# A change to a kernel

A Trainium2 kernel in Tile. Each change is traced through the code before it is run; then its result is given, and at the end why.

## The inputs

From the reference program:

~~~python
D_MODEL = 2048
BATCH = 1
SEQ = 256
DEPTH = 1
HEAD_DIM = 64
N_HEADS_TOTAL = D_MODEL // HEAD_DIM
N_HEADS_A = N_HEADS_TOTAL // 4
N_KV_A = N_HEADS_A // 4
N_HEADS_B = N_HEADS_TOTAL // 4
N_HEADS_C = N_HEADS_TOTAL // 2
BLOCK = 128
WINDOW_A = 128
DILATED_PAIRS = ((128, 1), (512, 4), (2048, 16))
N_BUCKETS = 32
T5_MAX_DIST = 2048
D_FF = 256 * (-(-(8 * D_MODEL // 3) // 256))
CONV_WIDTH = 3
EPS = 1e-6
NEG_INF = -1e30
A_Q = N_HEADS_A * HEAD_DIM
A_KV = N_KV_A * HEAD_DIM
B_W = N_HEADS_B * HEAD_DIM
C_W = N_HEADS_C * HEAD_DIM
IN_WIDTH = A_Q + 2 * A_KV + 3 * B_W + 3 * C_W
MIX_WIDTH = A_Q + B_W + C_W
DEPTH_2 = 2
GRID_W = 64
CTX_LEN = 256
N_MIXERS = 2
N_POOL_LAYERS = (DEPTH_2 + N_MIXERS - 1) // N_MIXERS
N_MLA_LAYERS = DEPTH_2 // N_MIXERS
POOL_WIDTH = D_MODEL
POOL_GROUPS = 4
POOL_GROUP_DIM = POOL_WIDTH // POOL_GROUPS
POOL_WINDOWS = (2, 4, 8, 16)
MLA_HEADS = 16
Q_LORA_RANK = 512
KV_LORA_RANK = 512
QK_NOPE_DIM = 128
QK_ROPE_DIM = 64
V_HEAD_DIM = 128
def setup_inputs(seed=0):
    out = dict(first_inputs(seed))
    for name, value in second_inputs(seed + 1).items():
        if name != "x":
            out[name + "_2"] = value
    return out
def setup_inputs(seed=0):
    import zlib
    import numpy as np
    out = dict(_drawn_inputs(seed))
    spreads = {}
    factors = {'a_q_gain': 6.169,
     'a_k_gain': 7.846,
     'a_sinks': 40.955,
     'c_q_gain': 4.794,
     'c_k_gain': 5.183,
     'mix_out_gain': 3.412,
     'ffn_norm': 4.783,
     'conv_b': 4.823,
     'ada_b_2': 35.284,
     'pool_b_grp_2': 64.0,
     'mla_q_norm_2': 34.713,
     'ctx_2': 2.82,
     'pre_norm_2': 5.004,
     'post_norm_2': 8.0,
     'pool_scale_2': 8.0,
     'mla_kv_norm_2': 8.0}
    for name, (base, spread) in spreads.items():
        noise = np.random.default_rng([zlib.crc32(name.encode()), seed]).standard_normal(out[name].shape)
        drawn = base * np.exp(spread * noise) if base else spread * noise
        out[name] = __import__('jax').numpy.asarray(drawn.astype(out[name].dtype))
    for name, factor in factors.items():
        out[name] = (out[name] * factor).astype(out[name].dtype)
    return out
~~~

## The kernel

This version passes the check below. Parts that the changes do not touch are left out, as marked.

~~~python
import math
from collections import deque
from contextlib import ExitStack
import numpy as np
import concourse.bass as bass
import concourse.tile as tile
from concourse import mybir
from concourse._compat import with_exitstack
F32 = mybir.dt.float32
F32R = mybir.dt.float32r
AF = mybir.ActivationFunctionType
ALU = mybir.AluOpType
AX = mybir.AxisListType
PSUM = bass.MemoryType.PSUM
P = 128
S = 256
D = 2048
KD = D // P
HD = 64
# ... lines 20 to 45 left out
NVEC = -(-_n // P) * P
NVT = NVEC // P
class Weights:
    RAW, SPL = 5, 3
    LEAD, SLEAD = 4, 2
    def __init__(self, nc, pool, units):
        self.nc, self.pool, self.units = nc, pool, units
        self.raw, self.hi, self.lo = {}, {}, {}
        self.i = 0
        self.loaded = 0
        self.split = 0
    def _load(self, u):
        key, src, ab, kind = self.units[u]
        t = self.pool.tile([P, 1024], F32, tag="wraw", name=f"wr{u}", bufs=self.RAW)
        n = ab[0] * ab[1]
        self.raw[u] = t
        if len(src.shape) == 4:
            dst = t[:, :n].rearrange("p (a h b) -> p a h b", a=src.shape[1], h=src.shape[2])
            for i in range(src.shape[1]):
                self.nc.sync.dma_start(dst[:, i], src[:, i])
        else:
            self.nc.sync.dma_start(t[:, :n].rearrange("p (a b) -> p a b", a=ab[0]), src)
    def _split(self, u):
        key, src, ab, kind = self.units[u]
        if kind != "split":
            return
        n = ab[0] * ab[1]
        hi = self.pool.tile([P, 1024], F32R, tag="whi", name=f"wh{u}", bufs=self.SPL)
        lo = self.pool.tile([P, 1024], F32R, tag="wlo", name=f"wl{u}", bufs=self.SPL)
        raw = self.raw[u]
# ... lines 76 to 94 stand in the diff
        u = self.i
        k, src, ab, kind = self.units[u]
        assert k == key, (k, key)
        self.i += 1
        self._ahead(u)
        n = ab[0] * ab[1]
        def v(t):
            return t[:, :n].rearrange("p (a b) -> p a b", a=ab[0])
        if kind == "split":
            r = v(self.hi.pop(u)), v(self.lo.pop(u))
            self.raw.pop(u)
            return r
        return v(self.raw.pop(u))
class Pipe:
    def __init__(self, every=1):
        self.queue, self.active, self.done, self.every = deque(), [], False, every
    def run(self):
        t = 0
        while self.queue or self.active or not self.done:
            for it in self.active:
                f = it[0][it[1]]
                it[1] += 1
                if f is not None:
                    f()
            self.active = [it for it in self.active if it[1] < len(it[0])]
            if self.queue and t % self.every == 0:
                item = self.queue.popleft()
                self.active.append([item, 1])
                if item[0] is not None:
                    item[0]()
            t += 1
            yield
class Kernel:
    def __init__(self, ctx, tc, io, out):
        self.ctx, self.tc, self.nc, self.io, self.out = ctx, tc, tc.nc, io, out
# ... lines 130 to 135 stand in the diff
        return (stack or self.ctx).enter_context(self.tc.tile_pool(name=name, reuse_waits="tile", **kw))
    def name(self, s):
        self.uid += 1
        return f"{s}_{self.uid}"
    def bank(self, b):
        return self.psum.tile([P, 512], F32, tag=f"b{b}", name=self.name(f"b{b}"))
    def vec(self, name, i):
        o = VOFF[name] + i
        return self.cols[:, o : o + 1]
    def work(self, tag, shape, dt=F32, bufs=2):
        return self.wk.tile([P] + list(shape), dt, tag=tag, name=self.name(tag), bufs=bufs)
    def transpose(self, out, in_):
        self.nc.tensor.transpose(out, in_, self.ident)
    def rstd(self, r, n):
        g = self.nc.gpsimd
        g.tensor_scalar(r, r, 1.0 / n, EPS, op0=ALU.mult, op1=ALU.add)
        e = self.nhalf
        if len(r.shape) == 3:
            e = e[:, : r.shape[1] * r.shape[2]].rearrange("p (a b) -> p a b", a=r.shape[1])
        else:
            e = e[:, : r.shape[1]]
        g.tensor_tensor(r, r, e, op=ALU.pow)
    def later(self, gen):
        self.bg.append(gen)
        return gen
    def steps(self, n=1):
        for _ in range(n):
            for g in list(self.bg):
                try:
                    next(g)
                except StopIteration:
                    self.bg.remove(g)
    def tick(self, n=1):
        while (self.W.peek() or ("",))[0] == "ada":
            self.ada_unit()
        self.steps(n)
    def finish(self, *gens):
        while any(g in self.bg for g in gens) if gens else self.bg:
            self.steps()
    def xs(self, bank, xh, xl, wh, wl, first, last):
        mm = self.nc.tensor.matmul
# ... lines 177 to 190 stand in the diff
            hi = dst(kt)[0]
            if shift is None:
                nc.scalar.activation(hi, ps[:, :S], AF.Copy, scale=gain(kt))
            else:
                nc.scalar.activation(hi, ps[:, :S], AF.Identity, scale=gain(kt), bias=shift(kt))
        for ps, kt in zip(parts, kts):
            hi, lo = dst(kt)
            if shift is None:
                nc.vector.scalar_tensor_tensor(lo, ps[:, :S], gain(kt), hi.bitcast(F32), op0=ALU.mult, op1=ALU.subtract)
            else:
                t = self.work("tsh", [256], bufs=2)
                nc.vector.tensor_scalar(t, ps[:, :S], gain(kt), shift(kt), op0=ALU.mult, op1=ALU.add)
                nc.vector.tensor_sub(lo, t, hi.bitcast(F32))
    def setup(self):
        nc, io = self.nc, self.io
        self.cp = self.pool("const")
        self.psum = self.pool("psum", space=PSUM)
        self.big = self.pool("big")
        self.wp = self.pool("weights")
        cp = self.cp
# ... lines 211 to 216 stand in the diff
        self.maskB = self.cst[:, 384:768]
        self.sel = self.cst[:, 768:770]
        self.nhalf = cp.tile([P, 32], F32, name="nhalf")
        nc.gpsimd.memset(self.nhalf, -0.5)
        self.cT = cp.tile([P, KD, 32], F32, name="cT")
        nc.gpsimd.memset(self.cT, 0.0)
        self.cols = cp.tile([P, NVEC], F32, name="cols")
        self.adaC = cp.tile([P, 2, 48, 2], F32, name="adaC")
        self.wka = self.pool("wka")
        self.ssq = self.wka.tile([P, 2, 4], F32, name="ssq")
        self.junk = self.wka.tile([P, 512], F32, name="junk")
# ... lines 228 to 251 stand in the diff
        _, l, cg, q = key
        w = self.W.next(key)
        if q == 0:
            self.ada_ps = self.bank(7)
        for j in range(4):
            nc.tensor.matmul(
                self.ada_ps[32 * j : 32 * j + 32, :256], self.cT[:, 4 * q + j, :], w[:, j, :], start=q == 0, stop=q == 3
            )
        if q == 3:
            self.later(self.ada_cols(l, cg, self.ada_ps))
    def ada_cols(self, l, cg, ps):
        nc = self.nc
# ... lines 264 to 269 stand in the diff
        t = self.wka.tile([P, 2, 2], F32, tag="adat", name=self.name("adat"), bufs=2)
        nc.vector.tensor_reduce(
            t, pt[:, :256].rearrange("p (b q r) -> p b r q", b=2, q=4)[:, :, 0:2, :], axis=AX.X, op=ALU.add
        )
        o = VOFF["ada_b"] + 48 * l + 2 * cg
        nc.vector.tensor_tensor(
            self.adaC[:, l, 2 * cg : 2 * cg + 2, :], t, self.cols[:, o : o + 2].unsqueeze(2).to_broadcast([P, 2, 2]), op=ALU.add
# ... lines 277 to 298 stand in the diff
        self.nc.gpsimd.dma_start(dst, ap)
    def mixing(self):
        nc, io, W = self.nc, self.io, self.W
        mm = nc.tensor.matmul
        st = ExitStack()
        xv = io["x"].rearrange("(t p) d -> p t d", p=P)
        xt = self.x0
# ... lines 306 to 333 stand in the diff
        self.hankel(H_C, 8, 16)
        self.hankel(H_A, 0, 8)
        gq = ap.tile([P, 2], F32, name="gq")
        nc.vector.tensor_scalar(gq[:, 0:1], self.vec("cq", 0), 0.125, None, op0=ALU.mult)
        nc.vector.tensor_scalar(gq[:, 1:2], self.vec("aq", 0), 0.125, None, op0=ALU.mult)
        nsink = ap.tile([P, 8], F32, name="nsink")
        nc.gpsimd.dma_start(nsink, io["a_sinks"].partition_broadcast(P))
        nc.gpsimd.tensor_scalar(nsink, nsink, -1.0, None, op0=ALU.mult)
        def hd(ap_):
            return ap_.rearrange("p (h d) -> p h d", d=HD)
        def head_rstd(ss, n):
            g = nc.gpsimd
            for tt in range(2):
                v = ss[:, tt, :n]
                g.tensor_scalar(v, v, r2[:, tt : tt + 1], EPS, op0=ALU.mult, op1=ALU.add)
                g.tensor_tensor(v, v, self.nhalf[:, :n], op=ALU.pow)
                g.tensor_scalar(v, v, r0[:, tt : tt + 1], None, op0=ALU.mult)
        def chunk_T(banks, gain, scale, dst):
            qn = self.work("qn", [2, 512], bufs=1)
            ids, bk = banks
            if gain is not None:
                sq = self.work("sq", [2, 512], bufs=1)
                ss = self.work("qss", [2, 8])
                for tt in range(2):
                    nc.scalar.activation(sq[:, tt, :], bk[tt], AF.Square)
                yield
                for tt in range(2):
                    nc.vector.tensor_reduce(ss[:, tt, :], hd(sq[:, tt, :]), axis=AX.X, op=ALU.add)
                head_rstd(ss, 8)
                yield
                yield
                for tt in range(2):
                    nc.vector.tensor_tensor(
                        hd(qn[:, tt, :]), hd(bk[tt]), ss[:, tt, :].unsqueeze(2).to_broadcast([P, 8, HD]), op=ALU.mult
                    )
            else:
                for tt in range(2):
                    nc.scalar.activation(qn[:, tt, :], bk[tt], AF.Copy, scale=r0[:, tt : tt + 1])
            yield
            pts = [self.bank(i) for i in ids]
            for i, pt in enumerate(pts):
                for b in range(2):
                    for tt in range(2):
                        c = (2 * i + b) * P
                        self.transpose(pt[:, b * S + tt * P : b * S + tt * P + P], qn[:, tt, c : c + P])
            yield
            for i, pt in enumerate(pts):
                o = dst[:, 2 * i : 2 * i + 2, :]
                nc.scalar.activation(
                    o, pt.rearrange("p (b t) -> p b t", b=2), AF.Copy, scale=gain if gain is not None else scale
                )
# ... lines 385 to 391 left out
        def soft_items(nheads, kT_of, qT, v_of, H, y_of, y0, sink, after):
            sh = {}
            def item(h):
# ... lines 395 to 397 left out
                parts = ((1, 0, 256), (0, 256, 128))
# ... lines 399 to 431 left out
                def s4():
                    pt = st_["pt"] = self.bank(5)
# ... lines 434 to 439 left out
                    nc.vector.tensor_copy(pT, st_["pt"][:, :384])
# ... lines 441 to 516 left out
        def norm_mix(y, w, k0):
            n = w // P
            ss = self.work("mss", [2, 2], bufs=1)
# ... lines 520 to 531 left out
            for k in range(k0, k0 + n, 2):
                st_ = {}
                def s4(k=k, st_=st_):
                    pt = st_["pt"] = self.bank(5)
                    for c in range(2):
                        for tt in range(2):
                            self.transpose(
                                pt[:, c * S + tt * P : c * S + tt * P + P], y[:, tt, (k - k0 + c) * P : (k - k0 + c + 1) * P]
                            )
                def s5(k=k, st_=st_):
                    self.split_T(
                        [st_["pt"][:, :S], st_["pt"][:, S:]], [k, k + 1], lambda kt: self.vec("mix", kt),
                        lambda kt: (self.T[:, kt, 0, 1, :], self.T[:, kt, 1, 1, :]),
                    )
                    ready.update((k, k + 1))
                items.append([None] * 4 + [s4, s5])
            pipe.queue.extendleft(reversed(items))
        def qkv(nm):
            return (
                ap.tile([P, 4, S], F32, tag="qT", name=nm + "qT", bufs=2),
# ... lines 552 to 574 stand in the diff
            pipe.queue.extend(items)
        yC = ap.tile([P, 2, 1024], F32, tag="yC", name="yC")
# ... lines 577 to 583 stand in the diff
                8, lambda h, kT=kT: kT[:, h // 2, :], qT, lambda h, V=V: lambda i: V[:, i, h * HD : (h + 1) * HD],
                H_C[:, 8 * ch : 8 * ch + 8, :], lambda: yC, 512 * ch, None,
                (lambda: self.later(norm_mix(yC, 1024, 8))) if ch else None,
            )
            self.later(queue_after([g1, g2, g3], items))
        qT, kT, V = qkv("b")
        g1 = self.later(chunk_T(group("bq", 512, 2, 8), None, 0.125, qT))
        g2 = self.later(chunk_T(group("bk", 512, 2, 8), None, 1.0, kT))
        g3 = self.later(chunk_V(group("bv", 512, 2, 8), V))
        self.later(queue_after([g1, g2, g3], stick_items(qT, kT, V, yB, lambda: self.later(norm_mix(yB, 512, 4)))))
        qT, kT, V = qkv("a")
        kT = kT[:, 0:2, :]
        V = V[:, :, 0:128]
        ids, bk = group("akv", 256, 4, 4)
        def a_kv():
            ss = self.work("qss", [2, 8])
            sq = self.work("sq", [2, 512], bufs=1)
            kn = self.work("qn", [2, 2, 128], bufs=1)
            for tt in range(2):
                nc.scalar.activation(sq[:, tt, :128], bk[tt][:, :128], AF.Square)
                nc.scalar.activation(V[:, tt, :], bk[tt][:, 128:256], AF.Copy, scale=r0[:, tt : tt + 1])
# ... lines 605 to 609 left out
            for tt in range(2):
                for sw in range(2):
                    src, r = hd(bk[tt][:, :128]), ss[:, tt, :2]
                    if sw:
                        src, r = src[:, ::-1, :], r[:, ::-1]
# ... lines 615 to 618 left out
            pt = self.bank(ids[0])
# ... lines 620 to 625 left out
        g1 = gq_ = self.later(chunk_T(group("aq", 512, 2, 8), gq[:, 1:2], None, qT))
        ya = []
        def y_a():
            if not ya:
                assert 15 in ready
                ya.append(ap.tile([P, 2, 1024], F32, tag="yC", name="yA"))
# ... lines 632 to 638 left out
        for hf in range(2):
            banks = {}
            for n, (u, cg) in enumerate(WO_ORDER):
# ... lines 642 to 651 left out
                if u == 0:
                    if hf == 0:
                        ids = [2 * (mmb[0] ^ cg) + tt for tt in range(2)]
                        if cg:
                            self.finish(gq_)
                    else:
                        ids = [4 + 2 * cg + tt for tt in range(2)]
                    for tt in range(2):
                        banks[cg, tt] = self.bank(ids[tt])
                wh, wl = W.next(("wo", hf, u, cg))
                for tt in range(2):
                    for i, k in enumerate(ks):
                        self.xs(
                            banks[cg, tt],
                            self.T[:, k, 0, 1, tt * P : tt * P + P], self.T[:, k, 1, 1, tt * P : tt * P + P],
                            wh[:, i, :], wl[:, i, :], u == 0 and i == 0, u == 7 and i == 1,
                        )
                    if tt == 0 and hf == 0 and u < 6:
                        self.steps()
                self.tick()
            g = self.later(self.residual([(2 * hf + cg, tt, banks[cg, tt]) for cg in range(2) for tt in range(2)], True))
            self.later(self.x1_T(hf, g))
    def residual(self, parts, squares):
        nc = self.nc
        prev = []
        for i in range(0, len(parts) + 2, 2):
            for c, tt, bank in parts[i : i + 2]:
                x = self.XR[:, tt, c * 512 : c * 512 + 512]
                nc.vector.tensor_add(x, x, bank)
            if squares:
                for c, tt, _ in prev:
                    self.sumsq(self.XR[:, tt, c * 512 : c * 512 + 512], self.ssq[:, tt, c : c + 1])
            prev = parts[i : i + 2]
            yield
    def x1_T(self, hf, after):
        while after in self.bg:
            yield
# ... lines 689 to 697 stand in the diff
        g = self.cp.tile([P, KD], F32, name=name)
        o = VOFF["pre"] + KD * l
        self.nc.vector.scalar_tensor_tensor(
            g, self.adaC[:, l, 16:32, v], 1.0, self.cols[:, o : o + KD], op0=ALU.add, op1=ALU.mult
        )
        return g
    def ffn(self):
        nc, io, W = self.nc, self.io, self.W
        st = ExitStack()
        T = self.T
        fp = self.pool("ffn", st)
        wk = self.wk = self.pool("ffn_w", st)
        r_bc = fp.tile([P, S], F32, name="r_bc")
        o = VOFF["c"]
        nc.scalar.activation(self.cT[:, :, 0:2], self.cols[:, o : o + 32].rearrange("p (v k) -> p k v", v=2), AF.Silu)
        def row_scale():
            ss = fp.tile([P, 2], F32, name="ss1")
            while len(self.h_ready) < KD:
                yield
            yield
            nc.vector.tensor_reduce(ss, self.ssq, axis=AX.X, op=ALU.add)
            self.rstd(ss, D)
            yield
            ps = self.bank(6)
# ... lines 722 to 758 left out
        def up_step(banks, f, keep, a):
            us = []
            yield from conv(banks, NFB + f, us)
            for i, u in enumerate(us):
                nc.vector.tensor_mul(u, u, keep[i])
            yield
            for i, u in enumerate(us):
                nc.scalar.copy(act[:, a + i, 0, :], u)
            yield
            for i, u in enumerate(us):
                nc.vector.tensor_sub(act[:, a + i, 1, :], u, act[:, a + i, 0, :].bitcast(F32))
        rot = [-1]
        def bank():
            rot[0] += 1
            return self.bank(rot[0] % 6)
        f0 = 0
        for si, n in enumerate(FFN_SEGS):
            last = si == len(FFN_SEGS) - 1
            if si == 1:
                self.later(self.ctx_norm(st))
            made = {}
            for a in range(0, n, 2):
                keep = []
                for half in range(2):
                    banks = [bank() for i in range(2)]
                    for u in range(4):
                        while 4 * u not in self.h_ready:
                            self.steps()
                        wh, wl = W.next(("up", f0 + a, half, u))
                        for i in range(2):
                            for kk in range(4):
                                k = 4 * u + kk
                                nc.tensor.matmul(
                                    banks[i].rearrange("p (h t) -> p h t", h=2), wh[:, kk, i * P : i * P + P], T[:, k, :, 0, :],
                                    start=k == 0, stop=False, skip_group_check=True,
                                )
                                nc.tensor.matmul(
                                    banks[i][:, :256], wl[:, kk, i * P : i * P + P], T[:, k, 0, 0, :],
                                    start=False, stop=k == KD - 1, skip_group_check=True,
                                )
                        self.tick()
                    if f0 + a == 0 and half == 0:
                        self.finish(rs)
                    if half == 0:
                        self.later(gate_step(banks, f0 + a, keep))
                    else:
                        made[a // 2] = self.later(up_step(banks, f0 + a, keep, a))
            for hf in range(2):
                banks = {}
                for u in range(n // 2):
                    self.finish(made[u])
                    for cg in range(2):
# ... lines 811 to 813 left out
                        wh, wl = W.next(("down", si, hf, u, cg))
# ... lines 815 to 825 left out
        st.close()
    def ctx_norm(self, st):
        nc = self.nc
        np_ = self.pool("norm_c", st)
        xc = np_.tile([P, 2, D], F32, name="xc")
        nc.sync.dma_start(xc, self.io["ctx"].rearrange("(t p) d -> p t d", p=P))
        ss = np_.tile([P, 2, 4], F32, name="ssc")
        r = np_.tile([P, 2], F32, name="rc")
        for _ in range(4):
            yield
        for c in range(4):
            for tt in range(2):
                self.sumsq(xc[:, tt, c * 512 : c * 512 + 512], ss[:, tt, c : c + 1])
            yield
        nc.vector.tensor_reduce(r, ss, axis=AX.X, op=ALU.add)
        self.rstd(r, D)
        yield
        for tt in range(2):
            nc.vector.tensor_scalar(xc[:, tt, :], xc[:, tt, :], r[:, tt : tt + 1], None, op0=ALU.mult)
            yield
        while self.ada_done < 16:
# ... lines 847 to 856 stand in the diff
        rot = [0]
        def h_of(k, h):
            return T[:, k, h, :, :].rearrange("p h t -> p (h t)")
        def products(banks, key, rhs, nk, sl=slice(0, 512), steps=1):
            for u in range(nk // 4):
                wh, wl = W.next(key + (u,))
                for i in range(2):
                    o = banks[i][:, sl]
                    for kk in range(4):
                        k = 4 * u + kk
                        c = slice(i * P, i * P + P)
                        mm(o, wh[:, kk, c], rhs(k, 0)[:, sl], start=k == 0, stop=False, skip_group_check=True)
                        mm(o, wh[:, kk, c], rhs(k, 1)[:, sl], start=False, stop=False, skip_group_check=True)
                        mm(o, wl[:, kk, c], rhs(k, 0)[:, sl], start=False, stop=k == nk - 1, skip_group_check=True)
                self.tick(steps)
# ... lines 872 to 874 left out
        s0 = ExitStack()
# ... lines 876 to 878 left out
        ss = np_.tile([P, 2], F32, name="ss2")
        def lat_norm():
            nc.vector.tensor_reduce(ss, self.ssq, axis=AX.X, op=ALU.add)
            self.rstd(ss, D)
            for c in range(4):
                for tt in range(2):
                    sl = slice(c * 512, c * 512 + 512)
# ... lines 886 to 893 left out
        first = pair()
# ... lines 895 to 897 left out
        st = ExitStack()
# ... lines 899 to 908 left out
        def pool_step(banks, g, pT, i0):
            w = POOL_WINDOWS[g]
            left, right = w // 2, w - 1 - w // 2
            us, ps = [], []
# ... lines 913 to 918 left out
            for u in us:
                src, n, o = u, S + w - 1, 8 - left
                step = 1
                while step < w:
# ... lines 923 to 925 left out
                    src, o = s, 0
# ... lines 927 to 998 left out
        xc = op_.tile([P, 2, D], F32, name="xc0")
# ... lines 1000 to 1005 left out
        r2 = op_.tile([P, 4, 4], F32, name="r2")
        g1 = []
# ... lines 1008 to 1014 left out
        def close_layer(v, banks):
# ... lines 1016 to 1021 left out
            for c in range(5):
                for t in range(2):
                    tt = 2 * v + t
                    if c < 4:
                        sl = slice(c * 512, c * 512 + 512)
# ... lines 1027 to 1038 left out
            for c in range(4):
                for t in range(2):
                    tt = 2 * v + t
                    sl = slice(c * 512, c * 512 + 512)
# ... lines 1043 to 1046 left out
            yield from self.to_T(
                lambda t: y[:, 2 * v + t, :], list(range(KD)), lambda k: g1[v][:, k : k + 1],
                lambda k: (T[:, k, 0, v, :], T[:, k, 1, v, :]), [4, 5, 6, 7] if v else [2, 3, 6, 7],
                shift=lambda k: self.adaC[:, 1, k, v : v + 1],
            )
        def xs_unit(banks, tts, wh, wl, u, half=False):
            for tt in tts:
                for i in range(2):
                    k = 2 * u + i
                    sl = slice((tt % 2) * P, (tt % 2) * P + P)
# ... lines 1057 to 1062 left out
        for cg in range(3):
            banks = {tt: self.bank(4 * (cg % 2) + tt) for tt in range(4)}
            for u in range(8):
                wh, wl = W.next(("po", cg, u))
# ... lines 1067 to 1075 left out
        for v in range(2):
            banks = {2 * v + t: self.bank((4, 5, 6, 7)[2 * v + t] if v == 0 else t) for t in range(2)}
            for u in range(8):
                wh, wl = W.next(("po", 3, v, u))
# ... lines 1080 to 1087 left out
    def gate_rows(self, l, v, dst, banks):
# ... lines 1089 to 1092 left out
        for c in range(4):
            ps = self.bank(banks[c % len(banks)])
# ... lines 1095 to 1101 left out
    def mla(self):
        nc, io, W, T = self.nc, self.io, self.W, self.T
# ... lines 1104 to 1106 left out
        for u in range(8):
            wh, wl = W.next(("mq", u))
            for tt in range(2):
                for i in range(2):
                    k = 2 * u + i
                    sl = slice(tt * P, tt * P + P)
# ... lines 1113 to 1119 left out
        st = ExitStack()
        bp = self.pool("mla", st)
# ... lines 1122 to 1127 left out
        def wq(tag, shape, bufs=2):
            return bp.tile([P] + shape, F32, tag=tag, name=self.name(tag), bufs=bufs)
# ... lines 1130 to 1136 left out
        def lat_pair(key, rhs, nk, banks):
            for u in range(nk // 4):
                wh, wl = W.next(key + (u,))
                for i in range(2):
                    b2 = banks[i].rearrange("p (h t) -> p h t", h=2)
                    for kk in range(4):
                        k = 4 * u + kk
                        c = slice(i * P, i * P + P)
                        mm(b2, wh[:, kk, c], rhs(k), start=k == 0, stop=False, skip_group_check=True)
                        mm(banks[i][:, :256], wl[:, kk, c], rhs(k)[:, 0, :], start=False, stop=k == nk - 1, skip_group_check=True)
                self.tick()
        def rows_T(src, gain, dst):
            n = len(src)
            ss = self.work("ss", [4], bufs=1)[:, :n]
            t = self.work("rows", [4, 512], bufs=1)
            for tt in range(n):
                self.sumsq(src[tt], ss[:, tt : tt + 1])
            yield
            self.rstd(ss, LORA)
            yield
            for tt in range(n):
# ... lines 1158 to 1164 stand in the diff
            for b in banks:
                t = self.work("gt", [S], bufs=4)
                nc.scalar.copy(t, b[:, 256:512])
                ts.append(t)
            yield
            for t, b in zip(ts, banks):
                nc.vector.tensor_add(t, t, b[:, :256])
            yield
            for i, t in enumerate(ts):
                nc.scalar.activation(sg[:, f + i, :], t, AF.Silu)
        def gates(fs):
            for f in fs:
                b = pair()
                lat_pair(("mg", f), lambda k: T[:, k, :, 0, :], KD, b)
# ... lines 1179 to 1188 left out
        for cg in range(2):
# ... lines 1190 to 1192 left out
            for u in range(8):
                wh, wl = W.next(("mkv", cg, u))
                for tt in range(4):
                    for i in range(2):
                        k = 2 * u + i
                        sl = slice((tt % 2) * P, (tt % 2) * P + P)
# ... lines 1199 to 1206 left out
        def rope_T(out, x):
            ps = self.bank(6)
# ... lines 1209 to 1214 left out
        def kv_step(before):
# ... lines 1216 to 1224 left out
            pt = self.bank(5)
# ... lines 1226 to 1244 left out
        def q_evac(outs, banks, rope=False):
# ... lines 1246 to 1272 left out
        def k_nope(j):
            banks = pair()
            wh, wl = W.next(("uk", j))
# ... lines 1276 to 1294 left out
        def values_of(j):
            banks = pair()
            wh, wl = W.next(("uv", j))
            for tt in range(4):
                o = banks[tt // 2][:, (tt % 2) * 256 : (tt % 2) * 256 + 256]
                sl = slice((tt % 2) * P, (tt % 2) * P + P)
# ... lines 1301 to 1349 left out
                (nc.scalar.copy if g else nc.vector.tensor_copy)(o.rearrange("p a b -> p (a b)"), d["pt"])
# ... lines 1351 to 1392 left out
        for hf in range(2):
# ... lines 1394 to 1441 left out
        for _ in y_evac(hold, 1):
            pass
        r = fp.tile([P, 2], F32, name="r3f")
        nc.vector.tensor_reduce(r, ssq, axis=AX.X, op=ALU.add)
# ... lines 1446 to 1453 left out
def _consts():
# ... lines 1455 to 1473 left out
    cst = np.concatenate([ident, triU, ones, m0, m1, sel, edge], axis=1)
# ... lines 1475 to 1507 left out
def _units(io):
    main, ada = [], deque()
    def cols(key, w, c0, c, kn, nk):
        for u in range(nk // kn):
            src = w[u * kn * P : (u + 1) * kn * P, c0 : c0 + c].rearrange("(k p) c -> p k c", p=P)
            main.append(((key, u), src, (kn, c), "split"))
    for l in range(2):
        for cg in range(24):
            for q in range(4):
                src = io["ada_w"][l, q * 512 : (q + 1) * 512, cg * 256 : (cg + 1) * 256]
                ada.append((("ada", l, cg, q), src.rearrange("(k p) c -> p k c", p=P), (4, 256), "raw"))
    w = io["w_in"]
    for key, c0, c, kn in (
        ("cq0", 2304, 512, 2), ("ck0", 3328, 512, 2), ("cv0", 4352, 512, 2),
        ("cq1", 2816, 512, 2), ("ck1", 3840, 512, 2), ("cv1", 4864, 512, 2),
        ("bq", 768, 512, 2), ("bk", 1280, 512, 2), ("bv", 1792, 512, 2), ("akv", 512, 256, 4), ("aq", 0, 512, 2),
    ):
        cols(key, w, c0, c, kn, KD)
    w = io["w_out"]
    for hf in range(2):
# ... lines 1528 to 1539 left out
        for hf in range(2):
# ... lines 1541 to 1580 left out
    for j in range(8):
        if j % 2 == 0:
            main.append((("uqr", j // 2, 0), wq[:, :, 2 * j : 2 * j + 4, 128:192], (4, 256), "split"))
        main.append((("uqn", j, 0), wq[:, :, 2 * j : 2 * j + 2, 0:128], (4, 256), "split"))
        main.append((("uk", j), wk[:, :, 2 * j : 2 * j + 2, 0:128], (4, 256), "split"))
        main.append((("uv", j), wk[:, :, 2 * j : 2 * j + 2, 128:256], (4, 256), "split"))
    for hf in range(2):
        for u in range(8):
            for cg in range(2):
                rows2(("mo", hf, u, cg), io["mla_w_out"], u, (2 * hf + cg) * 512)
    out = []
    for i, m in enumerate(main):
        out.append(m)
        if n_attn + 2 <= i < n_ffn and i % 2 == 0:
            out.append(ada.popleft())
        elif n_ffn <= i < n_pool - 4 and ada:
            out.append(ada.popleft())
    assert not ada
    return out
@with_exitstack
def tile_kernel(ctx: ExitStack, tc: tile.TileContext, *aps):
    nc = tc.nc
    io = dict(zip(_INS, aps))
# ... lines 1604 to 1612 stand in the diff
    K.pooling()
    K.mla()
_INS = [
    "x", "ctx", "w_in", "w_out", "w_up", "w_down", "ada_w", "pool_w_in", "pool_w_grp", "pool_w_out",
    "mla_w_in", "mla_w_uq", "mla_w_ukv", "mla_w_out", "rel_bias_table", "a_sinks", "fvec", "cst", "onehot", "rope",
]
def _arrays(inputs):
    i = {k: np.asarray(v) for k, v in inputs.items()}
    two = lambda a: np.concatenate([a.reshape(-1), a.reshape(-1)])
    parts = {
        "c": i["c_2"], "c_ctx": i["c_ctx_2"], "attn_norm": i["attn_norm"], "aq": two(i["a_q_gain"]),
        "ak": two(i["a_k_gain"]), "cq": two(i["c_q_gain"]), "ck": two(i["c_k_gain"]), "mix": i["mix_out_gain"],
# ... lines 1625 to 1629 left out
    flat = [parts[n].reshape(-1) for n, _ in _VEC]
    n = sum(a.size for a in flat)
    flat.append(np.zeros(NVEC * P - n, np.float32))
# ... lines 1633 to 1639 left out
def kernel(**inputs):
# ... lines 1641 to 1643 left out
    made = _arrays(inputs)
    arrays, args = {}, []
    for name in _INS:
        a = np.ascontiguousarray(made[name])
        arrays[f"in_{name}"] = a
        args.append(nc.dram_tensor(f"in_{name}", a.shape, mybir.dt.from_np(a.dtype), kind="ExternalInput").ap())
    args.append(nc.dram_tensor("out_x", (S, D), F32, kind="ExternalOutput").ap())
# ... lines 1651 to 1654 left out
~~~

## The check

Each version is built for the chip and then run in the instruction-level simulator with its race detector on. The run must end, and the outputs must be finite and agree with the reference within bounds. A version can fail by a data race, a semaphore race, a deadlock, NaN or inf, wrong values, a read of memory that it has not written, or a refusal by the build. The simulator fills memory that was never written with NaN and refuses most reads of bytes that still belong to an earlier tile. Tile gives a tile its slot at its first write; tiles of one tag take their slots in the order in which the code first writes them, while other ready work may be reordered; a deadlock over slots is found when the kernel is built.

## Change 1, to the kernel above

~~~diff
--- before.py
+++ after.py
@@ -76,19 +76,17 @@
         self.nc.scalar.copy(hi[:, :n], raw[:, :n])
         self.nc.vector.tensor_sub(lo[:, :n], raw[:, :n], hi[:, :n].bitcast(F32))
         self.hi[u], self.lo[u] = hi, lo
-    def start(self):
-        while self.loaded < self.LEAD:
+    def load(self, n):
+        while self.loaded < n:
             self._load(self.loaded)
             self.loaded += 1
-    def begin(self):
-        self._ahead(0)
-    def _ahead(self, u):
-        while self.loaded < min(len(self.units), u + self.LEAD + 1):
-            self._load(self.loaded)
-            self.loaded += 1
-        while self.split < min(len(self.units), u + self.SLEAD + 1):
+    def split_to(self, n):
+        while self.split < n:
             self._split(self.split)
             self.split += 1
+    def _ahead(self, u):
+        self.load(min(len(self.units), u + self.LEAD + 1))
+        self.split_to(min(len(self.units), u + self.SLEAD + 1))
     def peek(self):
         return self.units[self.i][0] if self.i < len(self.units) else None
     def next(self, key):
@@ -130,6 +128,7 @@
         self.uid = 0
         self.bg = []
         self.ada_done = 0
+        self.b6_held = False
         self.h_ready = set()
     def pool(self, name, stack=None, **kw):
         kw.setdefault("bufs", 1)
@@ -177,14 +176,21 @@
         mm(bank, xh, wh, start=first, stop=False)
         mm(bank, xh, wl, start=False, stop=False)
         mm(bank, xl, wh, start=False, stop=last)
-    def to_T(self, src, kts, gain, dst, banks, shift=None, each=2):
-        for i, kt in enumerate(kts):
-            pt = self.bank(banks[i % len(banks)])
-            for tt in range(2):
-                self.transpose(pt[:, tt * P : tt * P + P], src(tt)[:, i * P : (i + 1) * P])
-            self.split_T([pt], [kt], gain, dst, shift)
-            if i % each == each - 1:
-                yield
+    def to_T(self, src, kts, gain, dst, banks, shift=None, each=2, made=None):
+        waiting = []
+        for i in range(0, len(kts) + each, each):
+            parts = []
+            for j, kt in enumerate(kts[i : i + each]):
+                pt = self.bank(banks[(i + j) % len(banks)])
+                for tt in range(2):
+                    self.transpose(pt[:, tt * P : tt * P + P], src(tt)[:, (i + j) * P : (i + j + 1) * P])
+                parts.append((pt, kt))
+            if waiting:
+                self.split_T([p for p, _ in waiting], [k for _, k in waiting], gain, dst, shift)
+                if made is not None:
+                    made.update(k for _, k in waiting)
+            waiting = parts
+            yield
     def split_T(self, parts, kts, gain, dst, shift=None):
         nc = self.nc
         for ps, kt in zip(parts, kts):
@@ -211,6 +217,7 @@
         self.T = self.big.tile([P, KD, 2, 2, S], F32R, name="T")
         self.cst = cp.tile([P, NCST], F32, name="cst")
         nc.scalar.dma_start(self.cst[:, 0:128], io["cst"][:, 0:128])
+        nc.scalar.preload_act_table_set("natural_log_exp_and_others")
         self.ident = self.cst[:, 0:128]
         self.triU = self.cst[:, 128:256]
         self.ones = self.cst[:, 256:384]
@@ -228,24 +235,26 @@
         self.x0_st = ExitStack()
         self.x0p = self.pool("x0", self.x0_st)
         self.x0 = self.x0p.tile([P, 2, D], F32, name="x0")
+        fv = self.x0p.tile([P, NVT, P], F32, name="fv")
+        nc.scalar.dma_start(fv, io["fvec"].rearrange("(a p) c -> p a c", p=P))
         xv = io["x"].rearrange("(t p) d -> p t d", p=P)
-        for hf in range(2):
-            for tt in range(2):
-                sl = slice(hf * 1024, hf * 1024 + 1024)
-                nc.sync.dma_start(self.x0[:, tt, sl], xv[:, tt, sl])
-    def load_cols(self):
-        nc, io = self.nc, self.io
-        with ExitStack() as st:
-            vp = self.pool("vp", st)
-            fv = vp.tile([P, NVT, P], F32, name="fv")
-            nc.scalar.dma_start(fv, io["fvec"].rearrange("(a p) c -> p a c", p=P))
-            nc.gpsimd.dma_start(self.cst[:, 128:], io["cst"][:, 128:])
-            for a in range(0, NVT, 4):
-                pt = self.bank(4 + a // 4 % 3)
-                n = min(4, NVT - a)
-                for i in range(n):
-                    self.transpose(pt[:, i * P : (i + 1) * P], fv[:, a + i, :])
-                nc.vector.tensor_copy(self.cols[:, a * P : (a + n) * P], pt[:, : n * P])
+        self.W = Weights(nc, self.wp, _units(io))
+        for c in range(4):
+            sl = slice(c * 512, c * 512 + 512)
+            nc.sync.dma_start(self.x0[:, :, sl], xv[:, :, sl])
+            self.W.load(c + 1)
+        self.tab = self.x0p.tile([33, 24], F32, name="tab")
+        self.G = self.x0p.tile([33, 2, 384], F32, name="G")
+        nc.gpsimd.dma_start(self.tab[:32, :], io["rel_bias_table"])
+        nc.gpsimd.memset(self.tab[32:33, :], 1.0)
+        nc.gpsimd.dma_start(self.G, io["onehot"].rearrange("r (g c) -> r g c", g=2))
+        nc.gpsimd.dma_start(self.cst[:, 128:], io["cst"][:, 128:])
+        for a in range(0, NVT, 4):
+            pt = self.bank(6 + a // 4)
+            n = min(4, NVT - a)
+            for i in range(n):
+                self.transpose(pt[:, i * P : (i + 1) * P], fv[:, a + i, :])
+            nc.vector.tensor_copy(self.cols[:, a * P : (a + n) * P], pt[:, : n * P])
     def ada_unit(self):
         nc = self.nc
         key = self.W.peek()
@@ -264,6 +273,8 @@
         row = self.wka.tile([P, 256], F32, tag="adar", name=self.name("adar"), bufs=2)
         nc.scalar.copy(row, ps[:, :256])
         yield
+        while self.b6_held:
+            yield
         pt = self.bank(6)
         for b in range(2):
             self.transpose(pt[:, b * P : b * P + P], row[:, b * P : b * P + P])
@@ -277,22 +288,17 @@
         )
         self.ada_done += 1
     def bias_tables(self):
-        nc, io = self.nc, self.io
-        with ExitStack() as st:
-            bp = self.pool("bp", st)
-            tab = bp.tile([33, 24], F32, name="tab")
-            G = bp.tile([33, 2, 384], F32, name="G")
-            nc.gpsimd.dma_start(tab[:32, :], io["rel_bias_table"])
-            nc.gpsimd.memset(tab[32:33, :], 1.0)
-            nc.gpsimd.dma_start(G, io["onehot"].rearrange("r (g c) -> r g c", g=2))
-            scr = self.tc.dram_tile([24, 384], F32, name="vrow")
-            for i, (h0, n) in enumerate(((0, 8), (8, 16))):
-                ps = self.bank(4 + i)
-                nc.tensor.matmul(ps[:n, :384], tab[:, h0 : h0 + n], G[:, i, :], start=True, stop=True)
-                vr = bp.tile([16, 384], F32, name=f"vr{i}")
-                nc.vector.tensor_copy(vr[:n, :], ps[:n, :384])
-                nc.gpsimd.dma_start(scr[h0 : h0 + n, :], vr[:n, :])
-            self.scr = scr
+        nc = self.nc
+        scr = self.scr = self.tc.dram_tile([24, 384], F32, name="vrow")
+        heads = ((0, 8), (8, 16))
+        ps = [self.bank(4 + i) for i in range(2)]
+        for i, (h0, n) in enumerate(heads):
+            nc.tensor.matmul(ps[i][:n, :384], self.tab[:, h0 : h0 + n], self.G[:, i, :], start=True, stop=True)
+        yield
+        for i, (h0, n) in enumerate(heads):
+            vr = self.x0p.tile([16, 384], F32, name=f"vr{i}")
+            nc.vector.tensor_copy(vr[:n, :], ps[i][:n, :384])
+            nc.gpsimd.dma_start(scr[h0 : h0 + n, :], vr[:n, :])
     def hankel(self, dst, h0, n):
         src = self.scr[h0 : h0 + n, :]
         ap = bass.AP(src.tensor, src.offset, [[1, P], [384, n], [1, 256]])
@@ -306,28 +312,54 @@
         self.wk = self.x0p
         r0 = self.cp.tile([P, 2], F32, name="r0")
         r2 = self.cp.tile([P, 2], F32, name="r0s")
-        for c in range(4):
-            for _ in self.to_T(
-                lambda tt: xt[:, tt, c * 512 : c * 512 + 512], list(range(4 * c, 4 * c + 4)), lambda k: self.vec("attn_norm", k),
-                lambda k: (self.T[:, k, 0, 0, :], self.T[:, k, 1, 0, :]), [4, 5, 6, 7],
-            ):
-                pass
-            if c == 0:
-                W.begin()
-        nc.scalar.preload_act_table_set("natural_log_exp_and_others")
         ss = self.x0p.tile([P, 2, 4], F32, name="ss0")
-        for tt in range(2):
+        def x0_T():
+            yield from self.to_T(
+                lambda tt: xt[:, tt, :], list(range(KD)), lambda k: self.vec("attn_norm", k),
+                lambda k: (self.T[:, k, 0, 0, :], self.T[:, k, 1, 0, :]), [4, 5, 6, 7], made=x_ready,
+            )
+            yield
+            yield from self.bias_tables()
+        def x0_rstd():
             for c in range(4):
-                self.sumsq(xt[:, tt, c * 512 : c * 512 + 512], ss[:, tt, c : c + 1])
-        nc.vector.tensor_reduce(r0, ss, axis=AX.X, op=ALU.add)
-        self.rstd(r0, D)
-        nc.gpsimd.tensor_tensor(r2, r0, r0, op=ALU.mult)
-        nc.gpsimd.tensor_scalar(r2, r2, 1.0 / HD, None, op0=ALU.mult)
+                for tt in range(2):
+                    self.sumsq(xt[:, tt, c * 512 : c * 512 + 512], ss[:, tt, c : c + 1])
+                yield
+            nc.vector.tensor_reduce(r0, ss, axis=AX.X, op=ALU.add)
+            self.rstd(r0, D)
+            nc.gpsimd.tensor_tensor(r2, r0, r0, op=ALU.mult)
+            nc.gpsimd.tensor_scalar(r2, r2, 1.0 / HD, None, op0=ALU.mult)
+        mmb = [0]
+        x_ready = set()
+        def group(key, cols, ku, nku):
+            ids = [2 * mmb[0], 2 * mmb[0] + 1]
+            mmb[0] ^= 1
+            banks = [self.bank(i) for i in ids]
+            for u in range(nku):
+                while u * ku + ku - 1 not in x_ready:
+                    self.steps()
+                wh, wl = W.next((key, u))
+                for tt in range(2):
+                    for i in range(ku):
+                        k = u * ku + i
+                        self.xs(
+                            banks[tt][:, :cols],
+                            self.T[:, k, 0, 0, tt * P : tt * P + P], self.T[:, k, 1, 0, tt * P : tt * P + P],
+                            wh[:, i, :], wl[:, i, :], k == 0, k == KD - 1,
+                        )
+                self.tick()
+            return ids, banks
+        xg = self.later(x0_T())
+        self.steps()
+        W.split_to(1)
+        self.steps()
+        rg = self.later(x0_rstd())
+        first = group("cq0", 512, 2, 8)
+        self.finish(xg, rg)
         self.x0_st.close()
         self.xr_st = ExitStack()
         self.xr_pool = self.pool("xr", self.xr_st)
         H_C = self.xr_pool.tile([P, 16, S], F32, tag="xr", name="H_C")
-        self.bias_tables()
         ap = self.pool("attn", st)
         self.wk = self.pool("attn_w", st)
         H_A = ap.tile([P, 8, S], F32, name="H_A")
@@ -552,23 +584,6 @@
                 ap.tile([P, 4, S], F32, tag="kT", name=nm + "kT", bufs=2),
                 ap.tile([P, 2, 512], F32, tag="V", name=nm + "V", bufs=2),
             )
-        mmb = [0]
-        def group(key, cols, ku, nku):
-            ids = [2 * mmb[0], 2 * mmb[0] + 1]
-            mmb[0] ^= 1
-            banks = [self.bank(i) for i in ids]
-            for u in range(nku):
-                wh, wl = W.next((key, u))
-                for tt in range(2):
-                    for i in range(ku):
-                        k = u * ku + i
-                        self.xs(
-                            banks[tt][:, :cols],
-                            self.T[:, k, 0, 0, tt * P : tt * P + P], self.T[:, k, 1, 0, tt * P : tt * P + P],
-                            wh[:, i, :], wl[:, i, :], k == 0, k == KD - 1,
-                        )
-                self.tick()
-            return ids, banks
         def queue_after(gens, items):
             while any(g in self.bg for g in gens):
                 yield
@@ -577,7 +592,7 @@
         yB = ap.tile([P, 2, 512], F32, tag="yB", name="yB")
         for ch in range(2):
             qT, kT, V = qkv(f"c{ch}")
-            g1 = self.later(chunk_T(group(f"cq{ch}", 512, 2, 8), gq[:, 0:1], None, qT))
+            g1 = self.later(chunk_T(group("cq1", 512, 2, 8) if ch else first, gq[:, 0:1], None, qT))
             g2 = self.later(chunk_T(group(f"ck{ch}", 512, 2, 8), self.vec("ck", 0), None, kT))
             g3 = self.later(chunk_V(group(f"cv{ch}", 512, 2, 8), V))
             items = soft_items(
@@ -689,9 +704,8 @@
         for c in (2 * hf, 2 * hf + 1):
             yield from self.to_T(
                 lambda tt: self.XR[:, tt, c * 512 : c * 512 + 512], list(range(4 * c, 4 * c + 4)), lambda k: self.vec("ffn_norm", k),
-                lambda k: (self.T[:, k, 0, 0, :], self.T[:, k, 1, 0, :]), [0, 1, 2, 3] if not hf else [5, 6, 7], each=4,
+                lambda k: (self.T[:, k, 0, 0, :], self.T[:, k, 1, 0, :]), [0, 1, 2, 3] if not hf else [6, 7, 4, 5], made=self.h_ready,
             )
-            self.h_ready.update(range(4 * c, 4 * c + 4))
     def sumsq(self, src, acc):
         self.nc.scalar.activation(self.junk, src, AF.Square, accum_out=acc)
     def mod_cols(self, l, v, name):
@@ -847,10 +861,20 @@
             yield
         g = self.mod_cols(0, 1, "g0c")
         self.g0 = self.mod_cols(0, 0, "g0l")
-        yield from self.to_T(
-            lambda tt: xc[:, tt, :], list(range(KD)), lambda k: g[:, k : k + 1],
-            lambda k: (self.T[:, k, 0, 1, :], self.T[:, k, 1, 1, :]), [6], shift=lambda k: self.adaC[:, 0, k, 1:2],
-        )
+        for k in range(KD):
+            while self.b6_held:
+                yield
+            self.b6_held = True
+            pt = self.bank(6)
+            for tt in range(2):
+                self.transpose(pt[:, tt * P : tt * P + P], xc[:, tt, k * P : k * P + P])
+            yield
+            self.split_T(
+                [pt], [k], lambda k: g[:, k : k + 1], lambda k: (self.T[:, k, 0, 1, :], self.T[:, k, 1, 1, :]),
+                lambda k: self.adaC[:, 0, k, 1:2],
+            )
+            self.b6_held = False
+            yield
     def pooling(self):
         nc, io, W, T = self.nc, self.io, self.W, self.T
         mm = nc.tensor.matmul
@@ -1158,7 +1182,7 @@
                 nc.vector.tensor_scalar(t[:, tt, :], src[tt], ss[:, tt : tt + 1], None, op0=ALU.mult)
             yield
             for v in range(n // 2):
-                yield from self.to_T(lambda tt: t[:, 2 * v + tt, :], list(range(4)), gain, lambda k: dst(k, v), [4, 5])
+                yield from self.to_T(lambda tt: t[:, 2 * v + tt, :], list(range(4)), gain, lambda k: dst(k, v), [4, 5, 6, 7])
         cq = self.later(rows_T([b[:, :] for b in cq_banks], lambda k: self.vec("q_norm", k), lambda k, v: (cqT[:, k, 0, :], cqT[:, k, 1, :])))
         def gate_step(banks, f):
             ts = []
@@ -1604,9 +1628,6 @@
     ctx.enter_context(tc.manual_schedule())
     K = Kernel(ctx, tc, io, aps[len(_INS)])
     K.setup()
-    K.W = Weights(nc, K.wp, _units(io))
-    K.W.start()
-    K.load_cols()
     K.mixing()
     K.ffn()
     K.spill = tc.dram_tile([S, D], F32, name="x2s")
~~~

### Trace

1. Hunks in order.
- Weights: `start`/`begin` become `load(n)` and `split_to(n)`; tags wraw (5), whi/wlo (3).
- Kernel: `b6_held` flag.
- `to_T`: becomes a two-stage pipeline, with transposes of one pair issued a yield before that pair's split, and a `made` set.
- Setup: table preload moved; fv, tab and G now in the x0 pool; x loaded in four chunks; cols built through banks 6 and up.
- `ada_cols` waits on `b6_held`.
- `bias_tables`: a generator on banks 4 and 5.
- mixing: `x0_T`, `x0_rstd` and `group` interleaved through `x_ready`.
- `x1_T`: banks [0,1,2,3] or [6,7,4,5], `each` now 2, `made=self.h_ready`; the old `update(range(4 * c, 4 * c + 4))` is removed.
- `ctx_norm`: one k at a time on bank 6 under the flag.
- `rows_T`: banks [4,5,6,7].
- `tile_kernel`: three calls removed.

2. Weights. Setup calls `load(1)` to `load(4)`, so units 0 to 3 sit in four of five wraw slots. `W.split_to(1)` splits unit 0, whose raw is loaded. `next` for unit 0 calls `_ahead(0)`: load to 5, split to 3. Unit 5 is loaded at u=1, after unit 0's split is issued. The bounds still carry `min(len(self.units), ...)`. Closed.

3. Setup banks. Does `self.bank(6 + a // 4)` leave the eight banks? The names in fvec add to about 640 columns (conv 352 and ada_b 96 among them), so NVT is about 5, a takes 0 and 4, and the banks are 6 and 7. The `_VEC` table is left out, but 1024 columns would be needed to exceed bank 7. fv is written by its DMA before the transposes, and ident by an earlier DMA; Tile tracks both.

4. `x0_T`. With 16 kts and each=2: trip 0 transposes k 0,1 into banks 4,5. Trip 1 transposes 2,3 into 6,7 and splits 0,1. Trip 2 reuses 4,5, already split. The trip at i=14 fills 6,7 and splits 12,13; the trip at i=16 splits 14,15. `group` uses banks 0 and 1, so there is no overlap. Its wait is `while u * ku + ku - 1 not in x_ready`, the last k of the unit (u=0 waits for 1, u=7 for 15). `bias_tables` then takes 4 and 5, both split. `finish(xg, rg)` precedes `self.x0_st.close()`. r0 is written in `x0_rstd` before `chunk_T` is queued. Closed.

5. `ctx_norm` and `ada_cols`. ctx sets `b6_held`, transposes, yields, splits and clears. `ada_cols` tests the flag and, after `pt = self.bank(6)`, reaches its `tensor_reduce` with no yield between. The bank 6 tile of either is fully consumed before the other's begins. Closed for these two.

6. Does the consumer of `h_ready` still see complete units? The ffn loop says `while 4 * u not in self.h_ready`, then reads `T[:, k, :, 0, :]` for k = 4u to 4u+3. The old producer added four k at once. Now `made.update` adds a pair.

7. Run it by hand. On entry to ffn, bg holds residual(hf=1) and its `x1_T`. At u=0 and u=1 the k values come from hf=0 and are ready; each tick advances residual once. At u=2, 8 is absent. One step is residual's third yield. In the next, residual ends and is removed, then `x1_T` transposes 8 and 9 into banks 6 and 7. The next step transposes 10 and 11 into 4 and 5, splits 8 and 9, and adds {8, 9}. The loop exits, and matmuls for k=8..11 are issued.
T[:,10] and T[:,11] half 0 still hold the attention input from `x0_T`. The split of 10,11 comes later in program order, so Tile gives it a WAR edge, not a RAW one. Those products are finite and wrong. The same happens at u=3 with 14 and 15.

8. Does the new spread of `x1_T` over several ticks collide with bank 7's other user? `ada_unit` does `if q == 0: self.ada_ps = self.bank(7)`, keeps that tile through q=3, and then `ada_cols` copies it. Among the ffn units, ada units enter when `n_attn + 2 <= i < n_ffn` and i is even.
The definition of `n_attn` is left out. Its printed use fits the count of attention units: ten groups of 8, plus 4 for akv, is 84, and w_out adds the same number for each of two halves (16 each if WO_ORDER covers u 0..7 and cg 0..1), giving 116. On that reading it is even, and the first ada unit follows main unit 118, which is ("up", 0, 0, 2).

9. Continue from step 7 on that reading. After the u=2 matmuls, `tick` runs `ada_unit` before `steps`: q=0 takes bank 7 (k=9 is already split, so it is free) and writes it on TensorE. `steps` then splits 10 and 11. At u=3, 12 is absent. The next step starts c=3: a fresh `to_T` begins at banks[0], so k=12 goes to bank 6 and k=13 to bank 7.
Bank 7's tag has one slot. `ada_ps` still owes its q=1 matmul (after main unit 120, the next half), q=2, q=3 and the ScalarE copy. The transpose of k=13 is its tile's first write and must wait for `ada_ps` to be released. That release needs TensorE matmuls standing behind this transpose in the same order, which `manual_schedule` suggests is the order as written. With that order kept, nothing breaks the cycle.

10. Was this possible before the change? The old `to_T` with each=4 issued a whole chunk's transposes and splits in one step. The step that marked 8..11 also ran all of c=3 before yielding, so bank 7 was clear when ada q=0 came. The change removes that, and `b6_held` covers only bank 6.

11. Remaining places. `row_scale` takes bank 6 only after `len(self.h_ready) < KD` fails, when every split has been issued. `rows_T` on banks 6 and 7 meets `pair()` and `rope_T`, whose neighbouring lines are left out; no claim is made.

12. Weighing. Two faults come from `x1_T`. Stale T columns 10, 11, 14 and 15 give finite wrong values on every schedule. The bank 7 cycle between `ada_ps` and the transpose of k=13 rests on the even value of `n_attn`, which the unit list supports. A slot cycle is found when the kernel is built, before any value is computed, so it is expected to be met first. The forecast is a deadlock over bank 7, with wrong values behind it.

Verdict before the run: it deadlocks (chance of passing: 3 in 100).

### Result

The version deadlocked.

~~~text
DeadlockException: Deadlock detected!
Tile b7_298_3550 (needed by I-3551, InstMatmult from kernel.py::147) is waiting for a slot of tag 'b7' of pool 'psum' (bufs=1); all of that tag's slots are held by b7_296_3538.
Tile wr127_3634 (needed by I-3635, InstDMACopy from kernel.py::67) is waiting for a slot of tag 'wraw' of pool 'weights' (bufs=5); all of that tag's slots are held by wr122_3510, wr123_3532, wr124_3563, wr125_3598, wr126_3620.
If the tiles on a line above must be live at the same time, raise bufs= for their tag or give some of them another tag.
  line 1672, in kernel: with tile.TileContext(nc) as tc:
~~~

## Trying a fix

Step 9 found this: b7_296_3538 is `ada_ps`, and b7_298_3550 is k=13's transpose (I-3551); the wr127_3634 line follows from it. Step 7's early exit at `4 * u` is mended too. `x1_T` needs four banks outside 6 and 7, and the consumer needs a unit's last k.

~~~diff
--- before.py
+++ after.py
@@ -705,5 +705,5 @@
             yield from self.to_T(
                 lambda tt: self.XR[:, tt, c * 512 : c * 512 + 512], list(range(4 * c, 4 * c + 4)), lambda k: self.vec("ffn_norm", k),
-                lambda k: (self.T[:, k, 0, 0, :], self.T[:, k, 1, 0, :]), [0, 1, 2, 3] if not hf else [6, 7, 4, 5], made=self.h_ready,
+                lambda k: (self.T[:, k, 0, 0, :], self.T[:, k, 1, 0, :]), [0, 1, 2, 3] if not hf else [2, 3, 4, 5], made=self.h_ready,
             )
     def sumsq(self, src, acc):
@@ -797,5 +797,5 @@
                     banks = [bank() for i in range(2)]
                     for u in range(4):
-                        while 4 * u not in self.h_ready:
+                        while 4 * u + 3 not in self.h_ready:
                             self.steps()
                         wh, wl = W.next(("up", f0 + a, half, u))
~~~

The first ffn half holds banks 0 and 1, and `ada_ps` holds 7. Banks 2 to 5 are free then: the residual adds precede `x1_T`, and waiting for k=15 at u=3 ends its splits before the next half takes 2 and 3. Two pairs use four distinct banks. The remaining risk is in later `to_T` callers such as `close_layer` and `rows_T`, which now hold banks 4 to 7 across yields beside left-out bank choices. Passing is somewhat likelier than not. Chance of passing: 66 in 100.

The patched version passed the check.

The pass confirms both edits together; neither ran alone, and the patched version was not run on a chip. It cures the deadlock and keeps the two-stage `to_T`, giving up only products issued before their splits. Another place, not run, is `tick`: it could step `x1_T` to its end before it takes an ada unit. Merely skipping the unit would fail `assert k == key` at the next `W.next`. "four banks outside 6 and 7": of these two only 7 is barred. "hold banks 4 to 7": `close_layer` uses `[2, 3, 6, 7]` for v=0. `ada_ps` rests on left-out `n_attn`.

## Why change 1 failed

Each PSUM tag has one slot (bufs=1 in the message and in `pool`), so a tile's first write must not stand before an instruction that its holder still needs on the same engine. `manual_schedule` suggests the written order is kept. Before the change, `each=4` did a chunk's transposes and splits in one step, and the step that marked 8 to 11 also ran chunk 3.

On a chip. The build stops while the instructions are being ordered, so no program exists and nothing reaches a chip.

The trace in hindsight. Step 9 decided it, with step 8 supplying the position of the first ada unit and step 10 the old protection. Step 8 rested on left-out lines for `n_attn`; a raw tile numbered 122 still held beside 123 to 126 agrees with an ada unit at index 119, as 116 + 2 gives, since the q=1 unit would then be 122. Step 3 guessed NVT as about 5 without `_VEC`. Step 11 left `rows_T` against `pair()` and `rope_T` open; the patched version keeps that part and passed.

The second fault of step 7, products for k=10, 11, 14 and 15 issued before their splits, is real in the printed code, but no run showed it alone: the first stopped in the build, and the patched version has the guard `4 * u + 3`. That guard would not cure the deadlock by itself: it lets u=2 go once 11 is split, still before chunk 3.

To carry over. When a generator that did its work in one step is spread over several ticks, list who else takes each of its single-slot banks between those ticks and how long they hold it. Also recheck every guard that relied on a whole chunk being marked at once.
